# Constants wait and per-job scratch write in the Vector engine's attention scoring step

A Trainium2 kernel in raw Bass, reviewed for correctness before it was run.

## The reference

~~~python
import jax, jax.numpy as jnp
from jax import lax
import numpy as np
D_MODEL = 1024
BATCH = 1
SEQ = 256
DEPTH = 2
N_HEADS = 8
HEAD_DIM = 64
N_KV = 2
GROUP = N_HEADS // N_KV
ATTN_WIDTH = N_HEADS * HEAD_DIM
KV_WIDTH = N_KV * HEAD_DIM
N_BRANCH = 3
CMP_BLOCK = 32
CMP_STRIDE = 16
CMP_HIDDEN = 256
SEL_BLOCK = 64
N_SEL = 16
WINDOW = 512
Q_BLOCK = 64
FORCE_BONUS = 1e3
CONV_CH = D_MODEL - ATTN_WIDTH
CONV_WIDTH = 31
D_FF = 2816
EPS = 1e-6
SPLITS = [ATTN_WIDTH] + [KV_WIDTH] * 6 + [N_HEADS * N_BRANCH, CONV_CH, CONV_CH]
IN_WIDTH = sum(SPLITS)
kernel_name = "hymba_nsa_conformer_macaron"
def rms_norm(x, g):
    x32 = x.astype(jnp.float32)
    y = x32 * lax.rsqrt(jnp.mean(x32 * x32, axis=-1, keepdims=True) + EPS)
    return (y * g.astype(jnp.float32)).astype(x.dtype)
def layer_norm(x, g, b):
    x32 = x.astype(jnp.float32)
    mu = jnp.mean(x32, axis=-1, keepdims=True)
    var = jnp.mean(jnp.square(x32 - mu), axis=-1, keepdims=True)
    y = (x32 - mu) * lax.rsqrt(var + EPS)
    return (y * g.astype(jnp.float32) + b.astype(jnp.float32)).astype(x.dtype)
def swiglu(h, w_gate, w_up, w_down):
    return (jax.nn.silu(h @ w_gate) * (h @ w_up)) @ w_down
def alibi_slopes():
    return jnp.exp2(-8.0 * jnp.arange(1, N_HEADS + 1, dtype=jnp.float32) / N_HEADS)
def masked_softmax(s, mask):
    p = jax.nn.softmax(jnp.where(mask, s, -1e30), axis=-1)
    return p * mask.astype(p.dtype)
def compress(k, pos, w1, w2):
    B, S = k.shape[0], k.shape[1]
    chunks = k.reshape(B, S // CMP_STRIDE, CMP_STRIDE, N_KV, HEAD_DIM)
    blocks = jnp.concatenate([chunks[:, :-1], chunks[:, 1:]], axis=2)
    blocks = blocks + pos[None, None, :, None, :]
    nc = blocks.shape[1]
    flat = blocks.transpose(0, 1, 3, 2, 4).reshape(B, nc, N_KV, CMP_BLOCK * HEAD_DIM)
    return jax.nn.silu(flat @ w1) @ w2
def nsa_attention(q, k_cmp, v_cmp, k_slc, v_slc, k_win, v_win, gates,
                  pos_k, wk1, wk2, pos_v, wv1, wv2):
    B, S = q.shape[0], q.shape[1]
    scale = HEAD_DIM ** -0.5
    kc = compress(k_cmp, pos_k, wk1, wk2)
    vc = compress(v_cmp, pos_v, wv1, wv2)
    nc = kc.shape[1]
    ns = S // SEL_BLOCK
    n_sel = min(N_SEL, ns)
    cmp_start = jnp.arange(nc) * CMP_STRIDE
    cmp_end = cmp_start + CMP_BLOCK - 1
    sel_start = jnp.arange(ns) * SEL_BLOCK
    overlap = jnp.clip(jnp.minimum(cmp_start[:, None] + CMP_BLOCK, sel_start[None] + SEL_BLOCK)
                       - jnp.maximum(cmp_start[:, None], sel_start[None]), 0).astype(jnp.float32) / CMP_BLOCK
    ks_blocks = k_slc.reshape(B, ns, SEL_BLOCK, N_KV, HEAD_DIM).transpose(0, 3, 1, 2, 4)
    vs_blocks = v_slc.reshape(B, ns, SEL_BLOCK, N_KV, HEAD_DIM).transpose(0, 3, 1, 2, 4)
    pad = jnp.zeros((B, WINDOW, N_KV, HEAD_DIM), k_win.dtype)
    kw_pad = jnp.concatenate([pad, k_win], axis=1)
    vw_pad = jnp.concatenate([pad, v_win], axis=1)
    qg = q.reshape(B, S, N_KV, GROUP, HEAD_DIM)
    gg = jax.nn.sigmoid(gates.reshape(B, S, N_KV, GROUP, N_BRANCH))
    slopes = alibi_slopes().reshape(N_KV, GROUP)[None, :, :, None, None]
    bidx = jnp.arange(B)[:, None, None, None]
    gidx = jnp.arange(N_KV)[None, :, None, None]
    sel_offs = jnp.arange(SEL_BLOCK)
    win_offs = jnp.arange(Q_BLOCK + WINDOW) - WINDOW
    blk = jnp.arange(ns)
    def chunk(c):
        q0 = c * Q_BLOCK
        qc = lax.dynamic_slice_in_dim(qg, q0, Q_BLOCK, axis=1)
        gc = lax.dynamic_slice_in_dim(gg, q0, Q_BLOCK, axis=1)
        t = q0 + jnp.arange(Q_BLOCK)
        m_c = cmp_end[None, :] <= t[:, None]
        d_c = (t[:, None] - cmp_end[None, :]).astype(jnp.float32)
        s_c = jnp.einsum('bqgrd,bngd->bgrqn', qc, kc, preferred_element_type=jnp.float32) * scale - slopes * d_c
        p_c = masked_softmax(s_c, m_c)
        o_cmp = jnp.einsum('bgrqn,bngd->bqgrd', p_c.astype(vc.dtype), vc)
        imp = jnp.einsum('bgrqn,nj->bgqj', p_c, overlap)
        tb = t // SEL_BLOCK
        forced = (blk[None] == 0) | (blk[None] == tb[:, None]) | (blk[None] == tb[:, None] - 1)
        valid = blk[None] * SEL_BLOCK <= t[:, None]
        score = jnp.where(valid, imp + jnp.where(forced, FORCE_BONUS, 0.0), -jnp.inf)
        _, idx = lax.top_k(score, n_sel)
        kg = ks_blocks[bidx, gidx, idx].reshape(B, N_KV, Q_BLOCK, n_sel * SEL_BLOCK, HEAD_DIM)
        vg = vs_blocks[bidx, gidx, idx].reshape(B, N_KV, Q_BLOCK, n_sel * SEL_BLOCK, HEAD_DIM)
        pos = (idx[..., None] * SEL_BLOCK + sel_offs).reshape(B, N_KV, Q_BLOCK, n_sel * SEL_BLOCK)
        d_s = (t[None, None, :, None] - pos)[:, :, None]
        s_s = jnp.einsum('bqgrd,bgqkd->bgrqk', qc, kg, preferred_element_type=jnp.float32) \
            - slopes * d_s.astype(jnp.float32)
        s_s = s_s * 1.0 if False else s_s
        s_s = jnp.einsum('bqgrd,bgqkd->bgrqk', qc, kg, preferred_element_type=jnp.float32) * scale \
            - slopes * d_s.astype(jnp.float32)
        p_s = masked_softmax(s_s, d_s >= 0)
        o_slc = jnp.einsum('bgrqk,bgqkd->bqgrd', p_s.astype(vg.dtype), vg)
        kw = lax.dynamic_slice_in_dim(kw_pad, q0, Q_BLOCK + WINDOW, axis=1)
        vw = lax.dynamic_slice_in_dim(vw_pad, q0, Q_BLOCK + WINDOW, axis=1)
        kpos = q0 + win_offs
        d_w = t[:, None] - kpos[None]
        m_w = (d_w >= 0) & (d_w < WINDOW) & (kpos[None] >= 0)
        s_w = jnp.einsum('bqgrd,bkgd->bgrqk', qc, kw, preferred_element_type=jnp.float32) * scale \
            - slopes * d_w.astype(jnp.float32)
        p_w = masked_softmax(s_w, m_w)
        o_win = jnp.einsum('bgrqk,bkgd->bqgrd', p_w.astype(vw.dtype), vw)
        return gc[..., 0, None] * o_cmp + gc[..., 1, None] * o_slc + gc[..., 2, None] * o_win
    out = lax.map(chunk, jnp.arange(S // Q_BLOCK))
    return out.transpose(1, 0, 2, 3, 4, 5).reshape(B, S, ATTN_WIDTH)
def conv_module(a, b, w, bias, g, beta):
    u = a * jax.nn.sigmoid(b)
    y = lax.conv_general_dilated(u, w[:, None, :].astype(u.dtype), (1,), [(CONV_WIDTH - 1, 0)],
                                 dimension_numbers=('NWC', 'WIO', 'NWC'),
                                 feature_group_count=CONV_CH) + bias
    return jax.nn.silu(layer_norm(y, g, beta))
def setup_inputs(seed: int = 0) -> dict:
    key = jax.random.key(seed)
    ks = jax.random.split(key, 32)
    L, D, F = DEPTH, D_MODEL, D_FF
    def nrm(k, shape, scale):
        return jax.random.normal(k, shape, jnp.float32) * scale
    def gain(k, shape):
        return 1.0 + 0.02 * jax.random.normal(k, shape, jnp.float32)
    return {
        "x": nrm(ks[0], (BATCH, SEQ, D), 1.0),
        "ffn1_norm": gain(ks[1], (L, D)),
        "ffn1_w_gate": nrm(ks[2], (L, D, F), D ** -0.5),
        "ffn1_w_up": nrm(ks[3], (L, D, F), D ** -0.5),
        "ffn1_w_down": nrm(ks[4], (L, F, D), F ** -0.5),
        "mix_norm": gain(ks[5], (L, D)),
        "w_in": nrm(ks[6], (L, D, IN_WIDTH), D ** -0.5),
        "cmp_pos_k": nrm(ks[7], (L, CMP_BLOCK, HEAD_DIM), 0.02),
        "cmp_k_w1": nrm(ks[8], (L, CMP_BLOCK * HEAD_DIM, CMP_HIDDEN), (CMP_BLOCK * HEAD_DIM) ** -0.5),
        "cmp_k_w2": nrm(ks[9], (L, CMP_HIDDEN, HEAD_DIM), CMP_HIDDEN ** -0.5),
        "cmp_pos_v": nrm(ks[10], (L, CMP_BLOCK, HEAD_DIM), 0.02),
        "cmp_v_w1": nrm(ks[11], (L, CMP_BLOCK * HEAD_DIM, CMP_HIDDEN), (CMP_BLOCK * HEAD_DIM) ** -0.5),
        "cmp_v_w2": nrm(ks[12], (L, CMP_HIDDEN, HEAD_DIM), CMP_HIDDEN ** -0.5),
        "conv_w": nrm(ks[13], (L, CONV_WIDTH, CONV_CH), CONV_WIDTH ** -0.5),
        "conv_b": nrm(ks[14], (L, CONV_CH), 0.02),
        "conv_norm_g": gain(ks[15], (L, CONV_CH)),
        "conv_norm_b": nrm(ks[16], (L, CONV_CH), 0.02),
        "w_out": nrm(ks[17], (L, D, D), D ** -0.5),
        "ffn2_norm": gain(ks[18], (L, D)),
        "ffn2_w_gate": nrm(ks[19], (L, D, F), D ** -0.5),
        "ffn2_w_up": nrm(ks[20], (L, D, F), D ** -0.5),
        "ffn2_w_down": nrm(ks[21], (L, F, D), F ** -0.5),
        "final_norm": gain(ks[22], (D,)),
    }
def reference(x, ffn1_norm, ffn1_w_gate, ffn1_w_up, ffn1_w_down, mix_norm, w_in,
              cmp_pos_k, cmp_k_w1, cmp_k_w2, cmp_pos_v, cmp_v_w1, cmp_v_w2,
              conv_w, conv_b, conv_norm_g, conv_norm_b, w_out,
              ffn2_norm, ffn2_w_gate, ffn2_w_up, ffn2_w_down, final_norm):
    B, S = x.shape[0], x.shape[1]
    offsets = [int(v) for v in np.cumsum(SPLITS)[:-1]]
    for l in range(DEPTH):
        x = x + 0.5 * swiglu(rms_norm(x, ffn1_norm[l]), ffn1_w_gate[l], ffn1_w_up[l], ffn1_w_down[l])
        z = rms_norm(x, mix_norm[l]) @ w_in[l]
        q, kc, vc, ks_, vs_, kw, vw, gl, ga, gb = jnp.split(z, offsets, axis=-1)
        kv = lambda t: t.reshape(B, S, N_KV, HEAD_DIM)
        attn = nsa_attention(q, kv(kc), kv(vc), kv(ks_), kv(vs_), kv(kw), kv(vw), gl,
                             cmp_pos_k[l], cmp_k_w1[l], cmp_k_w2[l],
                             cmp_pos_v[l], cmp_v_w1[l], cmp_v_w2[l])
        conv = conv_module(ga, gb, conv_w[l], conv_b[l], conv_norm_g[l], conv_norm_b[l])
        x = x + jnp.concatenate([attn, conv], axis=-1) @ w_out[l]
        x = x + 0.5 * swiglu(rms_norm(x, ffn2_norm[l]), ffn2_w_gate[l], ffn2_w_up[l], ffn2_w_down[l])
    return rms_norm(x, final_norm)
_drawn_inputs = setup_inputs
def setup_inputs(seed=0):
    import zlib
    import numpy as np
    out = dict(_drawn_inputs(seed))
    spreads = {}
    factors = {'ffn1_norm': 4.539,
     'mix_norm': 3.734,
     'cmp_pos_k': 31.796,
     'cmp_pos_v': 41.551,
     'conv_norm_g': 21.02,
     'conv_norm_b': 21.821,
     'ffn2_norm': 5.711,
     'final_norm': 8.016,
     'conv_b': 8.0}
    for name, (base, spread) in spreads.items():
        noise = np.random.default_rng([zlib.crc32(name.encode()), seed]).standard_normal(out[name].shape)
        drawn = base * np.exp(spread * noise) if base else spread * noise
        out[name] = __import__('jax').numpy.asarray(drawn.astype(out[name].dtype))
    for name, factor in factors.items():
        out[name] = (out[name] * factor).astype(out[name].dtype)
    return out
~~~

## The kernel before

This version passed the check below.

Parts that the change does not touch are left out, as marked.

~~~python
import concourse.bass as bass
from concourse import mybir
F32 = mybir.dt.float32
F32R = mybir.dt.float32r
ALU = mybir.AluOpType
ACT = mybir.ActivationFunctionType
AX = mybir.AxisListType
P = 128
D_MODEL, SEQ, DEPTH = 1024, 256, 2
N_HEADS, HEAD_DIM, N_KV = 8, 64, 2
GROUP = N_HEADS // N_KV
D_FF = 2816
CONV_CH, CONV_WIDTH = 512, 31
PAD = CONV_WIDTH - 1
CMP_BLOCK, CMP_STRIDE = 32, 16
NC = SEQ // CMP_STRIDE - 1
EPS = 1e-6
BIG = 3.0e38
KT = D_MODEL // P
QT = SEQ // P
CT = CONV_CH // P
FC = D_FF // P
BANK = 512
UNIT = 1024
RING = 6
FFN_UNITS = 3 * FC
U_GLU, U_KC, U_VC, U_KS, U_KW, U_Q, U_V, U_GATE, U_W1K, U_W1V, U_W2, U_OUT = 0, 8, 9, 10, 11, 12, 16, 18, 19, 23, 27, 28
MIX_UNITS = 36
MIX0 = FFN_UNITS
FFN2_0 = MIX0 + MIX_UNITS
LAYER_UNITS = FFN2_0 + FFN_UNITS
assert MIX0 % RING == 0 and FFN2_0 % RING == 0 and LAYER_UNITS % RING == 0
C_N1, C_NM, C_N2 = 0, KT, 2 * KT
C_CB = 3 * KT
C_CG = C_CB + CT
C_CBETA = C_CG + CT
C_CW = C_CBETA + CT
C_POS = C_CW + CONV_WIDTH * CT
LAYER_COLS = C_POS + 2 * (CMP_BLOCK // 2)
N_JOBS = 12
TAPS = CONV_WIDTH * CT
def unit_g(c):
    return 0 if c == 0 else 2 + 3 * (c - 1)
def unit_d(c):
    return FFN_UNITS - 1 if c == FC - 1 else unit_g(c + 1) + 2
def job(n):
    br, m = divmod(n, 6)
    if m < 4:
        return br, 1, [(m, 2), (m + GROUP, 2)]
    g = 2 * (m - 4)
    return br, 0, [(g, 1), (g + GROUP, 1), (g + 1, 1), (g + 1 + GROUP, 1)]
def trunk(nc, w, xT, params, bias, cbias, cmask, eye, out):
    from contextlib import ExitStack
    ctx = ExitStack()
    with ctx:
        sb = lambda name, shape, dt=F32: ctx.enter_context(nc.sbuf_tensor(name, shape, dt))
        sem = lambda name: ctx.enter_context(nc.semaphore(name))
        bank = ctx.enter_context(nc.psum_tensor("bank", [P, 8, BANK], F32))
        raw = sb("raw", [P, RING, UNIT])
        whi = sb("whi", [P, RING, UNIT], F32R)
        wlo = sb("wlo", [P, RING, UNIT], F32R)
        x = sb("x", [P, KT, SEQ])
        sq = sb("sq", [P, KT, SEQ])
        xn = sb("xn", [P, KT, SEQ])
        xh = sb("xh", [P, KT, SEQ], F32R)
        xl = sb("xl", [P, KT, SEQ], F32R)
        std = sb("std", [P, SEQ])
        rstd = sb("rstd", [P, SEQ])
        sil = sb("sil", [P, 2, SEQ])
        hid = sb("hid", [P, 2, SEQ])
        hh = sb("hh", [P, 2, SEQ], F32R)
        hl = sb("hl", [P, 2, SEQ], F32R)
        table = sb("table", [P, DEPTH * LAYER_COLS + KT])
        cur = sb("cur", [P, LAYER_COLS])
        alibi = sb("alibi", [P, N_HEADS, 2 * P])
        calibi = sb("calibi", [P, QT * N_HEADS * NC])
        cok = sb("cok", [P, QT * N_HEADS * NC])
        ident = sb("ident", [P, P])
        ones = sb("ones", [P, P])
        eps = sb("eps", [P, 1])
        sig = sb("sig", [P, 2, SEQ])
        upad = sb("upad", [P, CT, PAD + SEQ])
        y = sb("y", [P, CT, SEQ])
        mu = sb("mu", [P, SEQ])
        yc = sb("yc", [P, CT, SEQ])
        ysq = sb("ysq", [P, CT, SEQ])
        ystd = sb("ystd", [P, SEQ])
        yrstd = sb("yrstd", [P, SEQ])
        yn, cz = ysq, yc
        qT = sb("qT", [P, GROUP, SEQ])
        kz = sb("kz", [P, 2, N_KV, SEQ])
        v = sb("v", [P, QT, 2 * P])
        gT = sb("gT", [24, SEQ])
        gate = sb("gate", [P, QT, 24])
        kk = sb("kk", [P, 2, N_KV, SEQ])
        flat = sb("flat", [P, 2, CMP_BLOCK // 2, N_KV * NC])
        fh = sb("fh", [P, 2, CMP_BLOCK // 2, N_KV * NC], F32R)
        fl = sb("fl", [P, 2, CMP_BLOCK // 2, N_KV * NC], F32R)
        w2 = sb("w2", [P, 384])
        chid = sb("chid", [N_KV * NC, 2, 2 * P])
        chidT = sb("chidT", [P, 4 * N_KV * NC])
        kcz = sb("kcz", [P, N_KV, NC])
        vcd = sb("vcd", [P, N_KV, GROUP * HEAD_DIM])
        cs = sb("cs", [P, QT * N_HEADS, NC])
        cmx = sb("cmx", [P, QT * N_HEADS])
        ce = sb("ce", [P, QT * N_HEADS, NC])
        csum = sb("csum", [P, QT * N_HEADS])
        cp = sb("cp", [P, QT, N_KV, GROUP, 32])
        cpT = sb("cpT", [P, QT, N_KV, P])
        ch, ah = xh[:, 0:CT, :], xh[:, CT:KT, :]
        cl, al = xl[:, 0:CT, :], xl[:, CT:KT, :]
        pr = xn[:, 0:4, :].rearrange("p (b a) t -> p b (a t)", b=2)
        nmax = sb("nmax", [P, 2, 4])
        prT = xn[:, 4:8, :].rearrange("p (b a) t -> p b (a t)", b=2)
        rsum = sb("rsum", [P, 2, QT, N_HEADS])
        rrec = sb("rrec", [P, 3, QT, N_HEADS])
        fac = sb("fac", [P, 3, QT, N_HEADS])
        oacc = sb("oacc", [P, QT, BANK])
        otmp = sq[:].rearrange("p (b t a) s -> p b t (a s)", b=2, t=QT)
        landed = [sem(f"landed{s}") for s in range(RING)]
        consts_in, x_in, out_done = sem("consts_in"), sem("x_in"), sem("out_done")
        setup_done = sem("setup_done")
        cur_ready = sem("cur_ready")
        hi_ready, lo_ready, unit_used = sem("hi_ready"), sem("lo_ready"), sem("unit_used")
        x_ready, sq_ready, ssum_ready = sem("x_ready"), sem("sq_ready"), sem("ssum_ready")
        std_ready, rstd_ready = sem("std_ready"), sem("rstd_ready")
        xn_ready, xh_ready, xl_ready = sem("xn_ready"), sem("xh_ready"), sem("xl_ready")
        y_ready = sem("y_ready")
        sil_ready, hid_ready, hh_ready, hl_ready = sem("sil_ready"), sem("hid_ready"), sem("hh_ready"), sem("hl_ready")
        sig_ready, glu_ready, tap_done = sem("sig_ready"), sem("glu_ready"), sem("tap_done")
        ysum_ready, mu_ready, yc_ready, ysq_ready = sem("ysum_ready"), sem("mu_ready"), sem("yc_ready"), sem("ysq_ready")
        yvar_ready, ystd_ready, yrstd_ready, yn_ready = sem("yvar_ready"), sem("ystd_ready"), sem("yrstd_ready"), sem("yn_ready")
        cz_ready, ch_ready, cl_ready = sem("cz_ready"), sem("ch_ready"), sem("cl_ready")
        kk_ready, kz_ready, q_ready, v_ready = sem("kk_ready"), sem("kz_ready"), sem("q_ready"), sem("v_ready")
        gT_ready, gate_turned, gate_ready = sem("gT_ready"), sem("gate_turned"), sem("gate_ready")
        flat_ready, fh_ready, fl_ready = sem("flat_ready"), sem("fh_ready"), sem("fl_ready")
        w2_ready, chid_ready, chid_turned, chidT_ready = sem("w2_ready"), sem("chid_ready"), sem("chid_turned"), sem("chidT_ready")
        cmpkv_done, cmpkv_ready, cscore_done = sem("cmpkv_done"), sem("cmpkv_ready"), sem("cscore_done")
        cs_step, ce_ready, cp_ready, cp_turned, cpT_ready, cpv_done = (
            sem("cs_step"), sem("ce_ready"), sem("cp_ready"), sem("cp_turned"), sem("cpT_ready"), sem("cpv_done"))
        scores_done, scored, probs, turned, prT_ready, pv_done = (
            sem("scores_done"), sem("scored"), sem("probs"), sem("turned"), sem("prT_ready"), sem("pv_done"))
        fac_step, o_step, o_turned, ah_ready, al_ready = (
            sem("fac_step"), sem("o_step"), sem("o_turned"), sem("ah_ready"), sem("al_ready"))
        block = ctx.enter_context(nc.Block())
        f32 = lambda ap: ap.bitcast(F32)
        @block.sync
        def _(sp):
            sp.dma_start(xn[:], xT).then_inc(x_in, 16)
            for s in range(RING):
                sp.dma_start(raw[:, s, :], w[s]).then_inc(landed[s], 16)
            sp.dma_start(table[:], params).then_inc(consts_in, 16)
            sp.dma_start(ident[:], eye).then_inc(consts_in, 16)
            sp.dma_start(alibi[:], bias).then_inc(consts_in, 16)
            sp.dma_start(calibi[:], cbias).then_inc(consts_in, 16)
            sp.dma_start(cok[:], cmask).then_inc(consts_in, 16)
            with sp.Fori(1, DEPTH * LAYER_UNITS // RING) as r:
                for s in range(RING):
                    sp.wait_ge(lo_ready, r * RING + (s - RING + 1))
                    sp.dma_start(raw[:, s, :], w[r * RING + s]).then_inc(landed[s], 16)
            for k in range(KT):
                sp.wait_ge(xn_ready, 3 * DEPTH * KT + k + 1)
                sp.dma_start(out[:, k, :], xn[:, k, :]).then_inc(out_done, 16)
            sp.wait_ge(out_done, 16 * KT)
        @block.gpsimd
        def _(pool):
            nc.gpsimd.memset(upad[:, :, 0:PAD], 0.0).then_inc(setup_done, 1)
            nc.gpsimd.memset(kz[:], 0.0).then_inc(setup_done, 1)
            nc.gpsimd.memset(kcz[:], 0.0).then_inc(setup_done, 1)
            nc.gpsimd.memset(vcd[:], 0.0).then_inc(setup_done, 1)
            nc.gpsimd.memset(cp[:], 0.0).then_inc(setup_done, 1)
            nc.gpsimd.memset(ones[:], 1.0).then_inc(setup_done, 1)
            nc.gpsimd.memset(eps[:], EPS).then_inc(setup_done, 1)
        SETUP = 7
        @block.scalar
        def _(act):
            def hi(l, n):
                act.wait_ge(landed[n % RING], l * (16 * LAYER_UNITS // RING) + 16 * (n // RING + 1))
                if n >= RING:
                    act.wait_ge(unit_used, l * LAYER_UNITS + (n - RING + 1))
                nc.scalar.copy(whi[:, n % RING, :], raw[:, n % RING, :]).then_inc(hi_ready, 1)
            def hi_in_loop(l, j, n):
                act.wait_ge(landed[n % RING], l * (16 * LAYER_UNITS // RING) + j * 16 + 16 * (n // RING + 1))
                act.wait_ge(unit_used, l * LAYER_UNITS + j * RING + (n - RING + 1))
                nc.scalar.copy(whi[:, n % RING, :], raw[:, n % RING, :]).then_inc(hi_ready, 1)
            def squares(q4):
                for b in range(4):
                    act.wait_ge(x_ready, q4 + (b + 1))
                    nc.scalar.activation(sq[:, 2 * b:2 * b + 2, :], x[:, 2 * b:2 * b + 2, :], ACT.Square).then_inc(sq_ready, 1)
            def root(q):
                act.wait_ge(ssum_ready, q + 1)
                nc.scalar.activation(std[:], bank[:, 7, 0:SEQ], ACT.Sqrt, scale=1.0 / D_MODEL,
                                     bias=eps[:, 0:1]).then_inc(std_ready, 1)
            def high_x(q8):
                for k in range(KT):
                    act.wait_ge(xn_ready, q8 + (k + 1))
                    nc.scalar.copy(xh[:, k, :], xn[:, k, :]).then_inc(xh_ready, 1)
            def silu(l, ffn, j, c):
                act.wait_ge(unit_used, l * LAYER_UNITS + j * RING + ((FFN2_0 if ffn else 0) + unit_g(c) + 1))
                nc.scalar.activation(sil[:, c % 2, :], bank[:, 4 + 2 * (c % 2), 0:SEQ], ACT.Silu).then_inc(sil_ready, 1)
            def ffn(l, f):
                base = FFN2_0 if f else 0
                last = LAYER_UNITS
                for c in (0, 1):
                    silu(l, f, 0, c)
                    for n in range(unit_g(c), unit_g(c + 1)):
                        hi(l, base + n + RING)
                with act.Fori(0, (FC - 4) // 2) as j:
                    for c in (2, 3):
                        silu(l, f, j, c)
                        for n in range(unit_g(c), unit_g(c + 1)):
                            hi_in_loop(l, j, base + n + RING)
                for c in (FC - 2, FC - 1):
                    silu(l, f, 0, c)
                    for n in range(unit_g(c), min(unit_g(c) + 3, FFN_UNITS - 1)):
                        if base + n + RING < last:
                            hi(l, base + n + RING)
            act.wait_ge(setup_done, SETUP)
            with act.Fori(0, DEPTH) as l:
                squares(l * 12)
                for n in range(3):
                    hi(l, n)
                root(l * 3)
                high_x(l * 24)
                for n in range(3, RING):
                    hi(l, n)
                ffn(l, 0)
                squares(l * 12 + 4)
                hi(l, MIX0 - 1 + RING)
                root(l * 3 + 1)
                high_x(l * 24 + 8)
                def done(u):
                    act.wait_ge(unit_used, l * LAYER_UNITS + (MIX0 + u + 1))
                for u in range(U_OUT):
                    done(u)
                    if u < U_KC and u % 2 == 0:
                        t = u // 2 % 2
                        nc.scalar.activation(sig[:, t, :], bank[:, 4 + 2 * t, 0:SEQ], ACT.Sigmoid).then_inc(sig_ready, 1)
                    if u in (U_KC, U_VC):
                        i = u - U_KC
                        for kv in range(N_KV):
                            src = bank[64 * kv:64 * kv + 64, 4 + i, :]
                            nc.scalar.copy(kk[0:64, i, kv, :], src[:, 0:SEQ]).then_inc(kk_ready, 1)
                            nc.scalar.copy(kk[64:128, i, kv, 0:SEQ - 1], src[:, 1:SEQ]).then_inc(kk_ready, 1)
                    if u in (U_KS, U_KW):
                        i = u - U_KS
                        for kv in range(N_KV):
                            r = slice(64 * kv, 64 * kv + 64)
                            nc.scalar.copy(kz[r, i, kv, :], bank[r, 6 + i, 0:SEQ]).then_inc(kz_ready, 1)
                    if U_Q <= u < U_V:
                        nc.scalar.copy(qT[:, u - U_Q, :], bank[:, u - U_Q, 0:SEQ]).then_inc(q_ready, 1)
                    if u == U_V + 1:
                        for t in range(QT):
# ... lines 254 to 303 left out
        def _(dve):
# ... lines 305 to 319 left out
                dve.wait_ge(std_ready, q + 1)
                nc.vector.reciprocal(rstd[:], std[:]).then_inc(rstd_ready, 1)
                dve.wait_ge(rstd_ready, q + 1)
            def normed(k, gains):
                nc.vector.scalar_tensor_tensor(out=xn[:, k, :], in0=x[:, k, :], scalar=gains[:, k:k + 1],
                                               in1=rstd[:], op0=ALU.mult, op1=ALU.mult).then_inc(xn_ready, 1)
            def low_x(q8, k):
                dve.wait_ge(xh_ready, q8 + (k + 1))
                nc.vector.tensor_tensor(xl[:, k, :], xn[:, k, :], f32(xh[:, k, :]), ALU.subtract).then_inc(xl_ready, 1)
            def norm(q, q8, gains):
                recip(q)
                for k in range(KT + 1):
                    if k < KT:
                        normed(k, gains)
                    if k:
                        low_x(q8, k - 1)
            def hidden(l, f, j, c):
                h0 = f * FC + c + 1
                dve.wait_ge(sil_ready, l * 2 * FC + j * 2 + h0)
                dve.wait_ge(unit_used, l * LAYER_UNITS + j * RING + ((FFN2_0 if f else 0) + unit_g(c) + 2))
                b = c % 2
                nc.vector.tensor_tensor(hid[:, b, :], bank[:, 5 + 2 * b, 0:SEQ], sil[:, b, :], ALU.mult).then_inc(hid_ready, 1)
                dve.wait_ge(hid_ready, l * 2 * FC + j * 2 + h0)
                nc.vector.tensor_copy(hh[:, b, :], hid[:, b, :]).then_inc(hh_ready, 1)
                dve.wait_ge(hh_ready, l * 2 * FC + j * 2 + h0)
                nc.vector.tensor_tensor(hl[:, b, :], hid[:, b, :], f32(hh[:, b, :]), ALU.subtract).then_inc(hl_ready, 1)
            def ffn(l, f):
                base = FFN2_0 if f else 0
                for c in (0, 1):
                    lo(l, base + unit_g(c) + RING)
                    hidden(l, f, 0, c)
                    for n in range(unit_g(c) + 1, unit_g(c + 1)):
                        lo(l, base + n + RING)
                with dve.Fori(0, (FC - 4) // 2) as j:
                    for c in (2, 3):
                        lo_in_loop(l, j, base + unit_g(c) + RING)
                        hidden(l, f, j, c)
                        for n in range(unit_g(c) + 1, unit_g(c + 1)):
                            lo_in_loop(l, j, base + n + RING)
                for c in (FC - 2, FC - 1):
                    for i, n in enumerate(range(unit_g(c), min(unit_g(c) + 3, FFN_UNITS - 1))):
                        if i == 1:
                            hidden(l, f, 0, c)
                        if base + n + RING < LAYER_UNITS:
                            lo(l, base + n + RING)
            dve.wait_ge(setup_done, SETUP)
            dve.wait_ge(x_in, 16)
            for b in range(4):
                nc.vector.tensor_copy(x[:, 2 * b:2 * b + 2, :], xn[:, 2 * b:2 * b + 2, :]).then_inc(x_ready, 1)
            dve.wait_ge(consts_in, 16 * 5)
            with dve.Fori(0, DEPTH) as l:
                nc.vector.tensor_copy(cur[:], table[:, bass.ds(l * LAYER_COLS, LAYER_COLS)]).then_inc(cur_ready, 1)
                for n in range(3):
                    lo(l, n)
                dve.wait_ge(cur_ready, l + 1)
                norm(l * 3, l * 24, cur[:, C_N1:C_N1 + KT])
                for n in range(3, RING):
                    lo(l, n)
                ffn(l, 0)
                residual(l * 12, 0.5)
                lo(l, MIX0 - 1 + RING)
                norm(l * 3 + 1, l * 24 + 8, cur[:, C_NM:C_NM + KT])
                def done(u):
                    dve.wait_ge(unit_used, l * LAYER_UNITS + (MIX0 + u + 1))
                def tap(i):
                    j, t = divmod(i, CT)
                    wj = cur[:, C_CW + i:C_CW + i + 1]
                    src = upad[:, t, j:j + SEQ]
                    if j == 0:
                        nc.vector.tensor_scalar(y[:, t, :], src, wj, cur[:, C_CB + t:C_CB + t + 1],
                                                ALU.mult, ALU.add).then_inc(tap_done, 1)
                    else:
                        dve.wait_ge(tap_done, l * TAPS + (i - CT + 1))
                        nc.vector.scalar_tensor_tensor(out=y[:, t, :], in0=src, scalar=wj, in1=y[:, t, :],
                                                       op0=ALU.mult, op1=ALU.add).then_inc(tap_done, 1)
                next_tap = 0
                for u in range(U_OUT):
                    if u < U_KC and u % 2 == 1:
                        t = u // 2
                        done(u)
                        dve.wait_ge(sig_ready, l * CT + (t + 1))
                        nc.vector.tensor_tensor(upad[:, t, PAD:PAD + SEQ], bank[:, 5 + 2 * (t % 2), 0:SEQ],
                                                sig[:, t % 2, :], ALU.mult).then_inc(glu_ready, 1)
                    if u == U_KC:
                        dve.wait_ge(glu_ready, l * CT + CT)
                    if u in (U_VC + 2, U_VC + 3):
                        i = u - U_VC - 2
                        dve.wait_ge(kk_ready, l * 8 + 4 * i + 4)
                        for kv in range(N_KV):
                            src = bass.AP if False else kk[:, i, kv, :].rearrange("p (n s) -> p s n", s=CMP_STRIDE)
                            for half in range(2):
                                a = src[:, 0:CMP_STRIDE:2, half:half + NC]
                                pos = cur[:, C_POS + 16 * i + 8 * half:C_POS + 16 * i + 8 * half + 8]
                                nc.vector.tensor_tensor(
                                    flat[:, i, 8 * half:8 * half + 8, kv * NC:(kv + 1) * NC], a,
                                    pos.rearrange("p (j o) -> p j o", o=1).to_broadcast([P, 8, NC]), ALU.add).then_inc(flat_ready, 1)
                        dve.wait_ge(flat_ready, l * 8 + 4 * i + 4)
                        nc.vector.tensor_copy(fh[:, i], flat[:, i]).then_inc(fh_ready, 1)
                        dve.wait_ge(fh_ready, l * 2 + i + 1)
                        nc.vector.tensor_tensor(fl[:, i], flat[:, i], f32(fh[:, i]), ALU.subtract).then_inc(fl_ready, 1)
                    if u == U_GATE + 1:
                        dve.wait_ge(gate_turned, l + 1)
                        nc.vector.tensor_copy(gate[:], bank[:, 7, 0:QT * 24].rearrange("p (t g) -> p t g", t=QT)).then_inc(gate_ready, 1)
                    if u + RING == U_W2:
                        dve.wait_ge(landed[(MIX0 + U_W2) % RING], l * (16 * LAYER_UNITS // RING) + 16 * ((MIX0 + U_W2) // RING + 1))
                        nc.vector.tensor_copy(w2[:], raw[:, (MIX0 + U_W2) % RING, 0:384]).then_inc(w2_ready, 1)
                    if u < U_OUT - 1:
                        lo(l, MIX0 + u + RING)
                    if u >= U_KC:
                        n_taps = 10 if u == U_KC else 6
                        for i in range(next_tap, min(next_tap + n_taps, TAPS)):
                            tap(i)
                        next_tap = min(next_tap + n_taps, TAPS)
                for i in range(next_tap, TAPS):
                    tap(i)
                dve.wait_ge(chid_turned, l + 1)
                nc.vector.tensor_copy(chidT[:], bank[:, 6, 0:4 * N_KV * NC]).then_inc(chidT_ready, 1)
                lo(l, MIX0 + U_OUT - 1 + RING)
                dve.wait_ge(cmpkv_done, l + 1)
                for kv in range(N_KV):
                    r = slice(64 * kv, 64 * kv + 64)
                    nc.vector.tensor_copy(kcz[r, kv, :], bank[r, 7, kv * NC:(kv + 1) * NC]).then_inc(cmpkv_ready, 1)
                for kv in range(N_KV):
                    for g in range(GROUP):
                        nc.vector.tensor_copy(vcd[32 * g:32 * g + NC, kv, g * HEAD_DIM:(g + 1) * HEAD_DIM],
                                              bank[0:NC, 7, 64 + 64 * kv:128 + 64 * kv]).then_inc(cmpkv_ready, 1)
                dve.wait_ge(cscore_done, l + 1)
                csf = cs[:].rearrange("p a n -> p (a n)")
                nc.vector.scalar_tensor_tensor(out=csf, in0=bank[:, 6, 0:QT * N_HEADS * NC], scalar=HEAD_DIM ** -0.5,
                                               in1=calibi[:], op0=ALU.mult, op1=ALU.add).then_inc(cs_step, 1)
                dve.wait_ge(cs_step, l * 5 + 1)
                nc.vector.tensor_reduce(cmx[:], cs[:], AX.X, ALU.max).then_inc(cs_step, 1)
                dve.wait_ge(cs_step, l * 5 + 2)
                nc.vector.tensor_tensor(cs[:], cs[:], cmx[:].rearrange("p (a o) -> p a o", o=1).to_broadcast([P, QT * N_HEADS, NC]),
                                        ALU.subtract).then_inc(cs_step, 1)
                def score(n):
                    br, qt, segs = job(n)
                    dve.wait_ge(scores_done, l * N_JOBS + (n + 1))
                    if n >= 2:
                        dve.wait_ge(turned, l * N_JOBS + (n - 1))
                    dve.wait_ge(consts_in, 16 * 5)
                    at = 0
                    for i, (h, kb) in enumerate(segs):
                        s = nc.vector.tensor_tensor_reduce(
                            pr[:, n % 2, at:at + P * kb], bank[:, 4 + n % 2, at:at + P * kb], alibi[:, h, 2 * P - P * kb:],
                            -(HEAD_DIM ** -0.5), BIG, ALU.add, ALU.min, nmax[:, n % 2, i:i + 1])
                        at += P * kb
                    s.then_inc(scored, 1)
                def copy_prT(n):
                    dve.wait_ge(turned, l * N_JOBS + (n + 1))
                    if n >= 2:
                        dve.wait_ge(pv_done, l * N_JOBS + (n - 1))
                    nc.vector.tensor_copy(prT[:, n % 2, :], bank[:, 6 + n % 2, :]).then_inc(prT_ready, 1)
                def factors(b, sums, gates, k0):
                    nc.vector.reciprocal(rrec[:, b], sums).then_inc(fac_step, 1)
                    dve.wait_ge(fac_step, l * 6 + k0 + 1)
                    nc.vector.tensor_tensor(fac[:, b], rrec[:, b], gates, ALU.mult).then_inc(fac_step, 1)
                    dve.wait_ge(fac_step, l * 6 + k0 + 2)
                def weigh(dst, src, b, qt):
                    nc.vector.tensor_tensor(
                        dst.rearrange("p (h d) -> p h d", h=N_HEADS), src.rearrange("p (h d) -> p h d", h=N_HEADS),
                        fac[:, b, qt, :].rearrange("p (h o) -> p h o", o=1).to_broadcast([P, N_HEADS, HEAD_DIM]),
                        ALU.mult).then_inc(o_step, 1)
                score(0)
                score(1)
                dve.wait_ge(ysum_ready, l + 1)
                nc.vector.tensor_scalar(mu[:], bank[:, 2, 0:SEQ], 1.0 / CONV_CH, None, ALU.mult).then_inc(mu_ready, 1)
                dve.wait_ge(mu_ready, l + 1)
                nc.vector.tensor_tensor(yc[:], y[:], mu[:].rearrange("p (o t) -> p o t", o=1).to_broadcast([P, CT, SEQ]),
                                        ALU.subtract).then_inc(yc_ready, 1)
                dve.wait_ge(ce_ready, l + 1)
                nc.vector.tensor_reduce(csum[:], ce[:], AX.X, ALU.add).then_inc(cs_step, 1)
                for qt in range(QT):
                    o = cp[:, qt].rearrange("p kv c n -> p c kv n")[:, :, :, 0:NC]
                    m = cok[:].rearrange("p (t c kv n) -> p t c kv n", t=QT, c=GROUP, kv=N_KV)[:, qt]
                    e = ce[:].rearrange("p (t c kv) n -> p t c kv n", t=QT, c=GROUP)[:, qt]
                    nc.vector.tensor_tensor(o, e, m, ALU.mult).then_inc(cp_ready, 1)
                for n in range(N_JOBS):
                    copy_prT(n)
                    if n + 2 < N_JOBS:
                        score(n + 2)
                    if n == 5:
                        dve.wait_ge(ystd_ready, l + 1)
                        nc.vector.reciprocal(yrstd[:], ystd[:]).then_inc(yrstd_ready, 1)
                    if n == 6:
                        dve.wait_ge(yrstd_ready, l + 1)
                        nc.vector.tensor_tensor(yn[:], yc[:], yrstd[:].rearrange("p (o t) -> p o t", o=1).to_broadcast([P, CT, SEQ]),
                                                ALU.mult).then_inc(yn_ready, 1)
                    if n == 7:
                        dve.wait_ge(gate_ready, l + 1)
                        dve.wait_ge(probs, l * N_JOBS + 6)
                        gsel = gate[:].rearrange("p t (b h) -> p t b h", b=3)
                        factors(1, rsum[:, 0], gsel[:, :, 1, :], 0)
                        dve.wait_ge(pv_done, l * N_JOBS + 6)
                        for qt in range(QT):
                            weigh(oacc[:, qt, :], bank[:, qt, :], 1, qt)
                dve.wait_ge(probs, l * N_JOBS + 12)
                factors(2, rsum[:, 1], gsel[:, :, 2, :], 2)
                dve.wait_ge(cs_step, l * 5 + 4)
                nc.vector.tensor_copy(cmx[:].rearrange("p (t kv c) -> p t kv c", t=QT, kv=N_KV),
                                      csum[:].rearrange("p (t c kv) -> p t kv c", t=QT, kv=N_KV)).then_inc(cs_step, 1)
                dve.wait_ge(cs_step, l * 5 + 5)
                factors(0, cmx[:].rearrange("p (t h) -> p t h", t=QT), gsel[:, :, 0, :], 4)
                dve.wait_ge(cp_turned, l + 1)
                nc.vector.tensor_copy(cpT[:].rearrange("p t k q -> p (t k q)"), bank[:, 6, :]).then_inc(cpT_ready, 1)
                dve.wait_ge(pv_done, l * N_JOBS + 12)
                for qt in range(QT):
                    weigh(otmp[:, 0, qt, :], bank[:, 2 + qt, :], 2, qt)
                dve.wait_ge(ch_ready, l + 1)
                nc.vector.tensor_tensor(cl, cz[:], f32(ch), ALU.subtract).then_inc(cl_ready, 1)
                dve.wait_ge(cpv_done, l + 1)
                for qt in range(QT):
                    weigh(otmp[:, 1, qt, :], bank[:, 4 + qt, :], 0, qt)
                dve.wait_ge(o_step, l * 8 + 4)
                nc.vector.tensor_tensor(oacc[:], oacc[:], otmp[:, 0], ALU.add).then_inc(o_step, 1)
                dve.wait_ge(o_step, l * 8 + 7)
                nc.vector.tensor_tensor(oacc[:], oacc[:], otmp[:, 1], ALU.add).then_inc(o_step, 1)
                for u in range(U_OUT, U_OUT + 2):
                    lo(l, MIX0 + u + RING)
                for b in range(2):
                    dve.wait_ge(ah_ready, l * 2 + b + 1)
                    nc.vector.tensor_tensor(al[:, 2 * b:2 * b + 2, :].rearrange("p a t -> p (a t)"), bank[:, 6 + b, :],
                                            f32(ah[:, 2 * b:2 * b + 2, :]).rearrange("p a t -> p (a t)"),
                                            ALU.subtract).then_inc(al_ready, 1)
                for u in range(U_OUT + 2, MIX_UNITS - 1):
                    lo(l, MIX0 + u + RING)
                residual(l * 12 + 4, 1.0)
                lo(l, FFN2_0 - 1 + RING)
                norm(l * 3 + 2, l * 24 + 16, cur[:, C_N2:C_N2 + KT])
                ffn(l, 1)
                residual(l * 12 + 8, 0.5)
            recip(DEPTH * 3)
            for k in range(KT):
                normed(k, table[:, DEPTH * LAYER_COLS:])
        @block.tensor
        def _(pe):
            mm = nc.tensor.matmul
            def parts(o, n, col, width, a_hi, a_lo, start, stop, more=False):
                s = n % RING
                wh, wl = whi[:, s, col:col + width], wlo[:, s, col:col + width]
                mm(o, wh, a_hi, start=start, stop=False, skip_group_check=more)
                mm(o, wh, a_lo, start=False, stop=False, skip_group_check=more)
                return mm(o, wl, a_hi, start=False, stop=stop, skip_group_check=more)
            def sum_squares(q, q4):
                for b in range(4):
                    pe.wait_ge(sq_ready, q4 + (b + 1))
                    for k in (2 * b, 2 * b + 1):
                        m = mm(bank[:, 7, 0:SEQ], ones[:], sq[:, k, :], start=(k == 0), stop=(k == KT - 1))
                m.then_inc(ssum_ready, 1)
            def split(at):
                pe.wait_ge(lo_ready, at)
            def project(n, o, width=P, x_from=None):
                for k in range(KT):
                    if x_from is not None:
                        pe.wait_ge(xl_ready, x_from + (k + 1))
                    m = parts(o, n, k * width, width, xh[:, k, :], xl[:, k, :], k == 0, k == KT - 1)
                m.then_inc(unit_used, 1)
            def to_residual(n, a_hi, a_lo, first, last):
                for m8 in range(KT):
                    m = parts(bank[:, m8 // 2, (m8 % 2) * SEQ:(m8 % 2 + 1) * SEQ], n, m8 * P, P, a_hi, a_lo,
                              first and m8 % 2 == 0, last, more=True)
                    if last and m8 % 2 == 1:
                        if m8 == KT - 1:
                            m.then_inc(y_ready, 1)
                        else:
                            m.then_inc(y_ready, 1)
                return m
            def ffn(l, f, x8):
                base = FFN2_0 if f else 0
                L = LAYER_UNITS
                def gate_up(c, j=None):
                    n, b = base + unit_g(c), 4 + 2 * (c % 2)
                    at, ht = l * L + n, l * 2 * FC + (f * FC + c - 1)
                    if j is not None:
                        at, ht = at + j * RING, ht + j * 2
                    if c >= 2:
                        pe.wait_ge(hid_ready, ht)
                    split(at + 1)
                    project(n, bank[:, b, 0:SEQ], x_from=x8 if c == 0 else None)
                    split(at + 2)
                    project(n + 1, bank[:, b + 1, 0:SEQ])
# ... lines 601 to 625 left out
            pe.wait_ge(setup_done, SETUP)
            pe.wait_ge(consts_in, 16 * 5)
            with pe.Fori(0, DEPTH) as l:
                sum_squares(l * 3, l * 12)
# ... lines 630 to 879 left out
def kernel(**inputs):
# ... lines 881 to 889 left out
    aps = [nc.dram_tensor(n, v.shape, F32, kind="ExternalInput").ap() for n, v in arrays.items()]
    out = nc.dram_tensor("outT", (128, 8, 256), F32, kind="ExternalOutput").ap()
# ... lines 892 to 896 left out
~~~

## The change

The scoring step of each attention job no longer waits again for the constant tables, because the Vector engine has already waited for all five loads before the layer loop. In place of that wait, the step clears a one-column scratch tensor, `held`, before the fused score-plus-bias reductions. The scores, the running minimum in `nmax` and every hand-over to the other engines are meant to stay as they were.

~~~diff
--- before.py
+++ after.py
@@ -109,8 +109,9 @@
         cpT = sb("cpT", [P, QT, N_KV, P])
         ch, ah = xh[:, 0:CT, :], xh[:, CT:KT, :]
         cl, al = xl[:, 0:CT, :], xl[:, CT:KT, :]
         pr = xn[:, 0:4, :].rearrange("p (b a) t -> p b (a t)", b=2)
+        held = sb("held", [P, 1])
         nmax = sb("nmax", [P, 2, 4])
         prT = xn[:, 4:8, :].rearrange("p (b a) t -> p b (a t)", b=2)
         rsum = sb("rsum", [P, 2, QT, N_HEADS])
         rrec = sb("rrec", [P, 3, QT, N_HEADS])
@@ -456,9 +457,9 @@
                     br, qt, segs = job(n)
                     dve.wait_ge(scores_done, l * N_JOBS + (n + 1))
                     if n >= 2:
                         dve.wait_ge(turned, l * N_JOBS + (n - 1))
-                    dve.wait_ge(consts_in, 16 * 5)
+                    nc.vector.memset(held[:], 0.0)
                     at = 0
                     for i, (h, kb) in enumerate(segs):
                         s = nc.vector.tensor_tensor_reduce(
                             pr[:, n % 2, at:at + P * kb], bank[:, 4 + n % 2, at:at + P * kb], alibi[:, h, 2 * P - P * kb:],
~~~

## The check

The check is the build for the chip, then a run in the instruction-level simulator with its race detector on. The run must end, and the outputs must be finite and agree with the reference within bounds. The ways it can end:

A. it passes
B. a data race: two accesses to the same memory (SBUF, PSUM or DRAM) that nothing orders, a PSUM bank conflict among them
C. a semaphore race: a wait that different increments can meet, or an increment or clear that is not ordered with a wait and can change what the wait sees
D. deadlock or hang: instructions wait on each other for ever, whether the build finds the cycle, the simulator stops, or the run times out
E. NaN or inf turns up in an output or on the way
F. wrong values: finite, but they differ from the reference by more than the check allows
G. a read of memory that was never written or still holds another tile's data, or an access out of bounds
H. the build refuses the kernel: no space, an operand or instruction that the hardware rules do not allow, or a check of the builder such as low-precision accumulation
I. the chip stops the program with an error

## The review, before the run

**The dropped wait.** `score` reads `alibi[:, h, 2 * P - P * kb:]`, which the sync queue loads with `sp.dma_start(alibi[:], bias).then_inc(consts_in, 16)`.
- Five loads increment `consts_in`, so its final value is 80, and nothing increments or clears it afterwards in the code shown.
- The Vector stream still holds `dve.wait_ge(consts_in, 16 * 5)` just before `with dve.Fori(0, DEPTH) as l:`. Only the full 80 meets it, so all five loads have landed.
- Every `score` call comes later in the same stream, so the removed wait was met on all 2 × 12 = 24 visits.
- `table`, `calibi` and `cok` already rely on that one earlier wait. Safe.

**Semaphore counts.** A wait consumes nothing, and the new `memset` carries no increment.
- `scored` still rises once per job, on the last reduction.
- `scores_done`, `turned`, `probs` and `pv_done` keep their thresholds. No new cycle or missing increment appears.

**Order of the reductions after the memset.** The waits on `scores_done` and, for n >= 2, on `turned` now stand directly in front of the memset. The reductions follow on the same in-order queue, so they cannot start before those waits are met. Reuse of `pr[:, n % 2]`, `nmax[:, n % 2]` and bank `4 + n % 2` is guarded as before. No PSUM access is added.

**`held` itself.** It is a separate SBUF tensor, aliased to nothing. Only `nc.vector.memset(held[:], 0.0)` writes it and nothing reads it. There is no read-after-write, no uninitialised read and no cross-engine access.

The remaining pair is write against write on the Vector engine. No semaphore proves the memset of job n-1 complete before that of job n starts:
- `score(0)` and `score(1)` are adjacent, and `scores_done >= 2` need not depend on `scored` from job 0.
- For n >= 2, `turned >= n - 1` covers job n-2 only.

This is the place that deserves the least trust. The kernel's explicit same-engine waits that can be seen, such as `rstd_ready` and `tap_done`, serve a result that is read again. The Trainium skill's VectorE page describes the stale same-engine case as a read after a write.

Two things speak for safety. The queue is in order. The kernel already relies on in-order completion: only the final segment does `s.then_inc(scored, 1)`, yet that single increment must cover the `pr` segments written by earlier reductions without one. Successive matmuls into one PSUM region are likewise unordered by semaphores. A detector that treats every same-engine overlap as a race would still report `held`, and no line of the kernel rules that out.

**Space.** Summing the declarations gives about 204,480 bytes per partition:
- the three weight rings take 73,728;
- `x`, `sq`, `xn`, `xh` and `xl` take 40,960;
- `flat`, `fh` and `fl` take 11,520;
- the rest follows from the listed shapes.

The Trainium skill's SBUF page leaves about 208 KiB, or 212,992 bytes. Four more bytes, or a padded slot, fit.

**Operand rules.** A float32 `[P, 1]` memset into SBUF from partition 0 is ordinary. The Vector and GpSimd shared port is no issue, because the GpSimd stream holds only the setup memsets, all finished before `dve.wait_ge(setup_done, SETUP)`.

**Numerics.** `held` feeds nothing. The scale, `BIG`, the alibi slices and the accumulated minimum are untouched, so the outputs should match the previous version.

Chances: A 0.54, B 0.39, C 0.01, D 0.01, E 0.005, F 0.01, G 0.01, H 0.02, I 0.005.

Forecast: A

## The result

The version failed with a data race.

~~~text
RaceCondition: Single-core race (core 0)
WRITE(held) without proper synchronization with prior op WRITE(held) which is DVE instruction #366, but this WRITE is only synchronized with DVE instructions through #364.
Prior Instruction I-1892 : DVE Memset wait:S[scores_done]>=R[DVE_tmp_1144] out=[dt.float32@held_set:[[1, 128], [1, 1]]] mode=Const constant=0 
Current Instruction I-1896 : DVE Memset wait:S[scores_done]>=R[DVE_tmp_1148] out=[dt.float32@held_set:[[1, 128], [1, 1]]] mode=Const constant=0 
~~~

## The repair

A later version passed the same check. Against the failing version:

~~~diff
--- before.py
+++ after.py
@@ -104,19 +104,19 @@
         cs = sb("cs", [P, QT * N_HEADS, NC])
         cmx = sb("cmx", [P, QT * N_HEADS])
         ce = sb("ce", [P, QT * N_HEADS, NC])
         csum = sb("csum", [P, QT * N_HEADS])
         cp = sb("cp", [P, QT, N_KV, GROUP, 32])
         cpT = sb("cpT", [P, QT, N_KV, P])
         ch, ah = xh[:, 0:CT, :], xh[:, CT:KT, :]
         cl, al = xl[:, 0:CT, :], xl[:, CT:KT, :]
         pr = xn[:, 0:4, :].rearrange("p (b a) t -> p b (a t)", b=2)
-        held = sb("held", [P, 1])
+        held = sb("held", [P, 2])
         nmax = sb("nmax", [P, 2, 4])
         prT = xn[:, 4:8, :].rearrange("p (b a) t -> p b (a t)", b=2)
         rsum = sb("rsum", [P, 2, QT, N_HEADS])
         rrec = sb("rrec", [P, 3, QT, N_HEADS])
         fac = sb("fac", [P, 3, QT, N_HEADS])
         oacc = sb("oacc", [P, QT, BANK])
         otmp = sq[:].rearrange("p (b t a) s -> p b t (a s)", b=2, t=QT)
         landed = [sem(f"landed{s}") for s in range(RING)]
         consts_in, x_in, out_done = sem("consts_in"), sem("x_in"), sem("out_done")
@@ -452,19 +452,19 @@
                 nc.vector.tensor_reduce(cmx[:], cs[:], AX.X, ALU.max).then_inc(cs_step, 1)
                 dve.wait_ge(cs_step, l * 5 + 2)
                 nc.vector.tensor_tensor(cs[:], cs[:], cmx[:].rearrange("p (a o) -> p a o", o=1).to_broadcast([P, QT * N_HEADS, NC]),
                                         ALU.subtract).then_inc(cs_step, 1)
                 def score(n):
                     br, qt, segs = job(n)
                     dve.wait_ge(scores_done, l * N_JOBS + (n + 1))
                     if n >= 2:
                         dve.wait_ge(turned, l * N_JOBS + (n - 1))
-                    nc.vector.memset(held[:], 0.0)
+                    nc.vector.memset(held[:, n % 2:n % 2 + 1], 0.0)
                     at = 0
                     for i, (h, kb) in enumerate(segs):
                         s = nc.vector.tensor_tensor_reduce(
                             pr[:, n % 2, at:at + P * kb], bank[:, 4 + n % 2, at:at + P * kb], alibi[:, h, 2 * P - P * kb:],
                             -(HEAD_DIM ** -0.5), BIG, ALU.add, ALU.min, nmax[:, n % 2, i:i + 1])
                         at += P * kb
                     s.then_inc(scored, 1)
                 def copy_prT(n):
                     dve.wait_ge(turned, l * N_JOBS + (n + 1))
~~~

## Which parts matter

Each of these was run through the same check:

- only the part of the repair at lines 113 to 113 (from `held = sb("held", [P, 1])`) of the failing version: failed with a data race, as before
- only the part of the repair at lines 461 to 461 (from `nc.vector.memset(held[:], 0.0)`) of the failing version: was refused by the build ("IndexError: slice (Some(1), Some(2), None) for dimension 1 is out of range [0, 1] for [128, 1] /   line 893, in kernel: trunk(nc, *aps, out) /   line 304, in trunk: @block.vector")

## Why

**The fault.** Every call of `score` now runs `nc.vector.memset(held[:], 0.0)`. The tensor is `held = sb("held", [P, 1])`, so each job writes the same column. The memset carries no increment, and nothing between `score(0)` and `score(1)` proves that job 0's memset has finished.

The calls `score(0)` and `score(1)` stand next to each other. For n = 0 and n = 1 the only wait in front of the memset is `dve.wait_ge(scores_done, l * N_JOBS + (n + 1))`. The `turned` wait applies only from n = 2. `scores_done` announces the scores that `score` reads from PSUM, so it need not depend on the Vector engine having finished job 0's memset.

**The numbers in the message.** Both printed memsets wait on `scores_done`, and their names differ by four, I-1892 and I-1896. That suits `score(0)` and `score(1)`, with job 0's two reductions between them.

The Vector engine's instructions can be counted in the first layer trip, from the first copy into `x` to the `cs` subtraction:
- 100 `lo` calls (units 0 to 99) and 66 in `hidden` (22 chunks of 3);
- 4 copies of `x`, 1 of `cur`, two norms of 17, and 4 for the residual;
- 4 GLU products, 12 for `flat`, `fh` and `fl`, 1 `gate`, 1 `w2`, 124 taps;
- 1 `chidT`, 10 for `kcz` and `vcd`, 3 for `cs`.

The sum is 365. It assumes one instruction per `lo` and four per residual, since both bodies are left out. On that count the subtraction is #365 and job 0's memset is #366.

The subtraction follows `dve.wait_ge(cs_step, l * 5 + 2)`, which proves the `cmx` reduction, #364, complete. No later wait before job 1's memset proves more. This gives "only synchronized with DVE instructions through #364" against a prior write at #366.

**The wait that was removed.** `dve.wait_ge(consts_in, 16 * 5)` has no part in this. It was already met before the layer loop and says nothing about `held`. The repair does not bring it back, and it passes.

**The repair.** It makes `held` two columns wide and lets job n write `held[:, n % 2:n % 2 + 1]`. Jobs 0 and 1 then touch different bytes. The next writer of a column is job n + 2.

That writer stands behind `dve.wait_ge(turned, l * N_JOBS + (n - 1))`, which for job n covers job n - 2. `turned` can count a job only after its probabilities exist, and those follow `s.then_inc(scored, 1)`, which comes after that job's memset in the Vector stream. The lines that link `scored` to `turned` are left out, but the same wait already protects `pr[:, n % 2]`. In the next layer trip, `dve.wait_ge(probs, l * N_JOBS + 12)` of the trip before has intervened.

So the repair removes the unordered overlap rather than hiding it.

**Which lines are needed.** Both are:
- With only the wider tensor, `held[:]` still covers both columns in every job, and the race remains.
- With only the sliced memset, column 1 does not exist in `[128, 1]`, and the build raises an IndexError.

Deleting the memset would also remove the pair, since nothing reads `held` (not run). The evidence does not say why a scratch write is wanted there.

## On a chip

No harm to the result should follow on a chip: both memsets write 0.0 to the same column and nothing shown reads `held`, so either order leaves the same bytes. This rests on the code. The Trainium skill's page "VectorE: DVE Perf Modes" measures stale same-engine reads after writes when no semaphore stands between, but reports nothing on write after write, so the hardware order of the two writes is not settled.

## The review in hindsight

The review named the pair that failed: "`score(0)` and `score(1)` are adjacent". Its general sentence, "No semaphore proves the memset of job n-1 complete before that of job n starts", is too wide: the wait on `mu_ready` stands between `score(1)` and `score(2)`, and the waits on `fac_step` stand between `score(9)` and `score(10)`. It gave B 0.39 and then chose A.

The step that went wrong is "The kernel already relies on in-order completion: only the final segment does `s.then_inc(scored, 1)`". That increment covers earlier instructions for an engine that waits on it. It does not show that two overlapping writes with no wait between them are accepted.

The precedent also has no overlap. `at += P * kb` moves each segment to new columns of `pr`, and `nmax[:, n % 2, i:i + 1]` gives each segment its own column. The matmul comparison concerns another engine and an accumulating destination.

Searching the visible code for a Vector rewrite of the same bytes without a wait would have found none. `pr` and `nmax` alternate by `n % 2` behind `turned`, and `y` and `cs` sit behind `tap_done` and `cs_step`. With no accepted example, the doubt over a detector that reports same-engine overlaps was still open when the forecast was made.

The rest of the review, on the dropped wait, the counts and the space, stands.

## What to carry to other kernels

When an instruction is added inside a repeated step, find its previous writer even on the same engine, and name the wait that proves that write complete. This detector reported a write after a write on one in-order queue, with no wait between them that proves the first complete, though the values are equal and nobody reads them. For an instruction without an increment, look for a later compute instruction's increment on the same engine that has been waited for before the new write. When a buffer is alternated, check that the allocation holds every slot, that the index selects them in turn, and that a wait spans the reuse distance.
